# A change to a kernel

A Trainium2 kernel in raw Bass. Each change is traced through the code before it is run; then its result is given, and at the end why.

## The inputs

From the reference program:

~~~python
D_MODEL = 2048
BATCH = 1
SEQ = 256
DEPTH = 1
HEAD_DIM = 64
A_Q_HEADS = 12
A_KV_HEADS = 4
A_GROUP = A_Q_HEADS // A_KV_HEADS
WINDOW = 128
BLOCK = 128
B_HEADS = 12
C_HEADS = 4
C_HEAD_DIM = 128
MEM_TOKENS = 256
N_BRANCHES = 3
A_WIDTH = A_Q_HEADS * HEAD_DIM
A_KV_WIDTH = A_KV_HEADS * HEAD_DIM
B_WIDTH = B_HEADS * HEAD_DIM
C_WIDTH = C_HEADS * C_HEAD_DIM
EPS = 1e-6
NEG = -1e30
IN_SIZES = (A_WIDTH, A_KV_WIDTH, A_KV_WIDTH, A_WIDTH,
            B_WIDTH, B_WIDTH, B_WIDTH, B_WIDTH, B_HEADS,
            C_WIDTH, C_WIDTH,
            N_BRANCHES * D_MODEL)
IN_WIDTH = sum(IN_SIZES)
IN_OFFSETS = tuple(int(o) for o in np.cumsum(IN_SIZES)[:-1])
N_MEM = 256
CONV_WIDTH = D_MODEL // 2
CONV_K = 3
HG_HEADS = 8
HG_KEY_DIM = 128
HG_VAL_DIM = D_MODEL // 2 // HG_HEADS
HG_FWIDTH = HG_HEADS * HG_KEY_DIM
HG_VWIDTH = HG_HEADS * HG_VAL_DIM
HG_CHUNK = 64
LOG_TINY = 1e-30
MEM_HEADS = 4
MEM_HEAD_DIM = D_MODEL // 2 // MEM_HEADS
BRANCH_WIDTH = D_MODEL // 2
def setup_inputs(seed=0):
    out = dict(first_inputs(seed))
    for name, value in second_inputs(seed + 1).items():
        if name != "x":
            out[name + "_2"] = value
    return out
def setup_inputs(seed=0):
    import zlib
    import numpy as np
    out = dict(_drawn_inputs(seed))
    spreads = {}
    factors = {'norm_gain': 6.48,
     'mem_norm_gain': 8.0,
     'q_gain_a': 8.0,
     'k_gain_a': 8.0,
     'sinks_a': 54.904,
     'q_gain_b': 8.0,
     'k_gain_b': 8.0,
     'q_gain_c': 8.0,
     'k_gain_c': 8.0,
     'hg_norm_w_2': 200.0,
     'norm_mix_post_2': 104.276,
     'norm_mem_2': 200.0,
     'norm_ffn_pre_2': 77.742,
     'norm_ffn_post_2': 165.503,
     'conv_ffn_b_2': 200.0,
     'conv_mix_w_2': 4.508,
     'norm_mix_pre_2': 8.0,
     'mem_2': 2.878,
     'w_mem_kv_2': 2.872}
    for name, (base, spread) in spreads.items():
        noise = np.random.default_rng([zlib.crc32(name.encode()), seed]).standard_normal(out[name].shape)
        drawn = base * np.exp(spread * noise) if base else spread * noise
        out[name] = __import__('jax').numpy.asarray(drawn.astype(out[name].dtype))
    for name, factor in factors.items():
        out[name] = (out[name] * factor).astype(out[name].dtype)
    return out
~~~

## The kernel

This version passes the check below. Parts that the changes do not touch are left out, as marked.

~~~python
from contextlib import ExitStack
import numpy as np
import concourse.bass as bass
from concourse import mybir
F32 = mybir.dt.float32
F32R = mybir.dt.float32r
U8 = mybir.dt.uint8
ALU = mybir.AluOpType
ACT = mybir.ActivationFunctionType
AX = mybir.AxisListType.X
P = 128
D = 2048
S = 256
T = S // P
KT = D // P
NB = 512
# ... lines 17 to 20 left out
HD = 64
AH, AKV, AG = 12, 4, 3
BH = 12
CH, CD = 4, 128
AW, AKW, BW, CW = AH * HD, AKV * HD, BH * HD, CH * CD
# ... lines 26 to 30 left out
BR = D // 2
HH, HK = 8, 128
MH, MD = 4, 256
FF = 5632
FT = FF // P
# ... lines 36 to 39 left out
V_CONV, V_HG = (0, 80), (0, 104)
# ... lines 41 to 46 left out
def shape_constants():
# ... lines 48 to 51 left out
    before = own + P
# ... lines 53 to 69 left out
    def after(self, engine, step, it=0):
        n = self.steps[engine]
        return self.sems[engine], it * len(n) + n.index(step) + 1
    def mark(self, engine, step):
        n = self.steps[engine]
        assert n[self.place[engine]] == step, (n[self.place[engine]], step)
        self.place[engine] = (self.place[engine] + 1) % len(n)
        return self.sems[engine], 1
# ... lines 78 to 87 left out
FULL = [2] * (KT // 2)
def plan():
    gate_a = FULL + [2, 2, 1, 1]
    gate_c = FULL + [1, 1, 1, 1]
# ... lines 92 to 102 left out
    phases, before = {}, None
    for name, times, sizes, blocks in spec:
        before = Phase(name, times, sizes, before)
        before.blocks = blocks
        phases[name] = before
# ... lines 108 to 114 left out
):
    phases, chunks = plan()
    ctx = ExitStack()
    def sem(name):
        return ctx.enter_context(nc.semaphore(name))
    base = (nc.sbuf_base + 31) // 32 * 32
    names = set()
    def at(name, offset, shape, dt=F32):
        assert name not in names
        names.add(name)
        return nc.alloc_sbuf_tensor_at(name, [P, *shape], dt, offset=base + offset)
    CHUNK = 2 * NB * 4
    TK = S * 4
    RAW_AT, HI_AT, LO_AT = 0, RING * CHUNK, 2 * RING * CHUNK
    X_AT = 3 * RING * CHUNK
    CONST_AT = X_AT + 2 * KT * TK
    O_AT = CONST_AT + 11776
    W_AT = O_AT + 48 * TK
# ... lines 133 to 137 left out
    oh = at("oh", O_AT, [24, S], F32R)
    ol = at("ol", O_AT + 24 * TK, [24, S], F32R)
# ... lines 140 to 162 left out
    rnx = const("rnx", [T])
# ... lines 164 to 176 left out
    pb = at("pb", W_AT + 16384, [T, 4 * BW])
    pc = at("pc", W_AT + 40960, [T, 2 * CW])
# ... lines 179 to 182 left out
    y1 = at("y1", W_AT, [T, D])
# ... lines 184 to 187 left out
    a_kt = at("a_kt", W_AT + 45056, [2, S])
# ... lines 189 to 192 left out
    a_kn = at("a_kn", W_AT + 55296, [T, AKW])
# ... lines 194 to 217 left out
    hg = at("hg", W_AT, [4, T, BR])
    cv = at("cv", W_AT + 32768, [3, T, BR])
    mq = at("mq", W_AT + 57344, [T, BR])
# ... lines 221 to 223 left out
    d_q = at("d_q", O_AT + 18 * TK, [T, MD])
    d_k = at("d_k", O_AT + 20 * TK, [T, MD])
    d_qt = at("d_qt", O_AT + 22 * TK, [2, S])
    d_kt = at("d_kt", O_AT + 40 * TK, [2, S])
    d_p = at("d_p", O_AT + 42 * TK, [T, S])
    d_pt = at("d_pt", O_AT + 44 * TK, [T, S])
    qt = at("qt", W_AT + 32768, [HH, S])
    zt = at("zt", W_AT + 40960, [HH, S])
    H_AT = W_AT + 49152
    h_a = at("h_a", H_AT, [S])
    h_l = at("h_l", H_AT + 1024, [S])
    h_pre = at("h_pre", H_AT + 2048, [S])
    h_suf = at("h_suf", H_AT + 3072, [S])
    h_k = at("h_k", H_AT + 4096, [S])
    h_e = at("h_e", H_AT + 5120, [S])
    h_g = at("h_g", H_AT + 6144, [S])
    h_sc = at("h_sc", H_AT + 8192, [T, P])
    h_off = at("h_off", H_AT + 9216, [P])
    h_o = at("h_o", H_AT + 9728, [T, HK])
    h_ls = at("h_ls", H_AT + 10752, [S])
    h_d = at("h_d", H_AT + 11776, [S])
    y2 = at("y2", W_AT, [T, D])
    mix = at("mix", W_AT, [T, D])
    x2 = at("x2", W_AT + 16384, [T, D])
    gpost = at("gpost", W_AT + 32768, [D])
    F_W = W_AT + 40960
    f_g = at("f_g", F_W, [T, NB])
    f_v = at("f_v", F_W + 4096, [T, NB])
# ... lines 252 to 257 left out
    tp = [ctx.enter_context(nc.psum_tensor(f"tp{n}", [P, NB], F32)) for n in range(2)]
    sc = [ctx.enter_context(nc.psum_tensor(f"sc{n}", [P, NB], F32)) for n in range(2)]
# ... lines 260 to 284 left out
    win_prep = Stage(sem, "win_prep", pe=["k"], act=["sq", "rt", "silu", "k"], dve=["ms", "e", "r", "kn"])
# ... lines 286 to 296 left out
    fg = Stage(
        sem, "fg",
# ... lines 299 to 301 left out
    ub_split = Stage(sem, "ub_split", **split_steps(3))
    me_prep = Stage(sem, "me_prep", act=["sq0", "sq1", "rt", "silu"], dve=["ms0", "ms1", "e", "r"])
    me = Stage(sem, "me", pe=["qk", "s", "pt", "o"], act=["q", "k", "p", "pt"], dve=["qn", "kn", "m", "rd", "on", "u"])
    uc_split = Stage(sem, "uc_split", **split_steps(2))
# ... lines 306 to 311 left out
    ma = Stage(sem, "ma", pe=["q", "k", "s", "pt", "o"], act=["sq", "sk", "q", "k", "p", "pt"], dve=["m", "rd", "u"])
    ym_split = Stage(sem, "ym_split", **split_steps(4))
    hg_prep = Stage(sem, "hg_prep", pe=[f"t{n}" for n in range(8)], act=[f"t{n}" for n in range(8)] + ["silu"])
# ... lines 315 to 323 left out
    hr = Stage(
        sem, "hr", pe=["d"] + [f"s{n}" for n in LV] + ["s7", "o"],
        act=[f"e{k}{n}" for n in range(8) for k in "lr"] + ["off", "sq0", "sq1", "rt"],
        dve=hr_dve + ["e", "r", "on", "u"])
    yb_split = Stage(sem, "yb_split", **split_steps(4))
# ... lines 329 to 382 left out
    def stationary(name, block):
# ... lines 384 to 388 left out
        if name.startswith("gate"):
            if block == 0:
                return xh, xl, own
            first = {"gate_a": 16, "gate_b": 0, "gate_c": 6, "gate_conv": 0, "gate_mem": 16, "gate_hg": 8}[name]
# ... lines 393 to 401 left out
    def run(engine, name, body, first=None, last=None):
        ph = phases[name]
        begin, end = 0, ph.times
        if first or ph.c0 == 0:
            (first or body)(ph, 0)
            begin = 1
        if last:
            end -= 1
        if end - begin == 1:
            body(ph, begin)
        elif end > begin:
            with engine.Fori(begin, end) as i:
                body(ph, i)
        if last:
            last(ph, end)
    def late(side):
        return lambda i, j: side(i, j - 1)
# ... lines 419 to 422 left out
    def end_phase(engine, name, wait=True):
        engine.drain().then_inc(phase_end, 1)
        if wait:
            engine.wait_ge(*ended(name))
# ... lines 427 to 430 left out
        def rows(dst, vec, n, landed=in_const):
# ... lines 432 to 511 left out
    def _(pe):
        def mm(o, lhsT, rhs, start=True, stop=True):
            return nc.tensor.matmul(o, lhsT, rhs, start=start, stop=stop)
        def tr(o, in_):
            k = in_.shape[0]
            return nc.tensor.transpose(o, in_, ident[0:k, :])
        def chunk(ph, i, j, pos):
            blk, k0, size, last = pos
            pair = blk % 2
# ... lines 521 to 535 left out
        def stream(side, ready=None):
            def body(ph, i):
                for j, pos in enumerate(positions(ph)):
                    if ready:
                        ready(i, j)
                    chunk(ph, i, j, pos)
                    side(i, j)
            return body
        nothing = lambda i, j: None
        def split(st, src, ready, n, kts=None):
            bank = tp[n % 2]
            if n >= 2:
                pe.wait_ge(*st.after("dve", f"l{n - 2}"))
            if ready:
                pe.wait_ge(*ready)
            for kk in range(2):
                for t in range(T):
                    ins = tr(bank[:, kk * S + t * P:kk * S + (t + 1) * P], src(t, (2 * n + kk) * P))
            ins.then_inc(*st.mark("pe", f"t{n}"))
        def norm_split(st, src, n):
            split(st, src, st.after("dve", "n1"), n)
        def stepwise(st, src, ready, side):
# ... lines 558 to 563 left out
            def have(i, j):
                if i == 0 and j < BANKS:
                    pe.wait_ge(*st.after("dve", f"l{j}"))
            return stream(ahead, have)
        pe.wait_ge(in_first, 16 * 2)
        nc.tensor.transpose(sc[0][:, 0:KT], vrow[0:KT, V_NORM[0]], ident[0:KT, 0:KT]).then_inc(*setup.mark("pe", "vn"))
        def vectors(i, j):
            if i == 1 and j == 0:
                pe.wait_ge(in_const, 16 * N_CONST)
                pe.wait_ge(*setup.after("dve", "vn"))
                for g in range(3):
# ... lines 575 to 589 stand in the diff
                        ins = tr(tp[0][:, pair * S + t * P:pair * S + (t + 1) * P], a_qn[:, t, 2 * pair:2 * pair + 2, :].rearrange("p h d -> p (h d)"))
                ins.then_inc(*win.mark("pe", "q"))
# ... lines 592 to 608 left out
            if 6 <= j < 10:
                g = j - 6
                pe.wait_ge(*win.after("act", "p", i))
                if g >= 2:
                    pe.wait_ge(*win.after("act", f"pt{g - 2}", i))
# ... lines 614 to 621 stand in the diff
                for t in range(T):
                    for k in range(KT):
# ... lines 624 to 638 left out
            if j == 15:
                pe.wait_ge(*fg_prep.after("dve", "c"))
                for t in range(T):
                    ins = tr(sc[1][0:BH, t * P:(t + 1) * P], cq[:, t])
                ins.then_inc(*fg_prep.mark("pe", "ct"))
# ... lines 644 to 650 stand in the diff
                for what, src, bank in (("q", b_qn, tp[0]), ("k", b_kn, tp[1])):
                    pe.wait_ge(*fg.after("dve", f"{what}n", i))
                    for n, w in pairs:
                        for t in range(T):
                            ins = tr(bank[0:w, n * S + t * P:n * S + (t + 1) * P], src[:, t].rearrange("p h d -> p (h d)")[:, n * P:n * P + w])
                    ins.then_inc(*fg.mark("pe", what))
            if j in (1, 2):
                for g in ((0, 1) if j == 1 else (2,)):
                    pe.wait_ge(*fg.after("act", "k", i))
# ... lines 660 to 665 left out
            if 7 <= j < 10:
# ... lines 667 to 672 left out
                mm(o, b_pt[:, g % 2, 2], v(1), start=False).then_inc(*fg.mark("pe", f"o{g}"))
            if 6 <= j < 9:
                g = j - 6
                pe.wait_ge(*fg.after("act", "p", i))
                if g >= 2:
                    pe.wait_ge(*fg.after("act", f"pt{g - 2}", i))
# ... lines 679 to 690 stand in the diff
                for n, src in enumerate((c_qn, c_kn)):
                    for t in range(T):
                        ins = tr(tp[0][:, n * S + t * P:n * S + (t + 1) * P], src[:, t])
                ins.then_inc(*me.mark("pe", "qk"))
            if j == 2:
                pe.wait_ge(*me.after("act", "k", i))
                for t in range(T):
                    ins = mm(sc[0][:, t * S:(t + 1) * S], c_qt[:, t * P:(t + 1) * P], c_kt[:])
                ins.then_inc(*me.mark("pe", "s"))
            if j == 5:
                pe.wait_ge(*me.after("act", "p", i))
# ... lines 702 to 704 left out
                ins.then_inc(*me.mark("pe", "pt"))
            if j == 7:
                pe.wait_ge(*me.after("act", "pt", i))
                for t in range(T):
                    for m in range(T):
# ... lines 710 to 736 stand in the diff
                pe.wait_ge(*conv.after("dve", "u", i))
                for what, src, bank in (("u", u_st, tp[0]), ("b", cb_st, tp[1])):
                    for n in range(2):
                        for t in range(T):
                            ins = tr(bank[:, n * S + t * P:n * S + (t + 1) * P], src[:, t, n])
                    ins.then_inc(*conv.mark("pe", what))
            if j == 5:
                pe.wait_ge(*conv.after("dve", "y", i))
                for what, src, bank in (("q", d_q, tp[0]), ("k", d_k, tp[1])):
                    pe.wait_ge(*ma.after("act", f"s{what}", i))
# ... lines 747 to 757 left out
            if j == 10:
                pe.wait_ge(*ma.after("act", "p", i))
# ... lines 760 to 762 left out
                ins.then_inc(*ma.mark("pe", "pt"))
            if j == 12:
                pe.wait_ge(*ma.after("act", "pt", i))
                for t in range(T):
                    for m in range(T):
                        ins = mm(sc[1][:, t * MD:(t + 1) * MD], d_pt[:, m, t * P:(t + 1) * P],
# ... lines 769 to 778 stand in the diff
            for h in range(2):
                for t in range(T):
# ... lines 781 to 787 stand in the diff
                if j == 0:
                    pe.wait_ge(*hp.after("dve", "k", it))
                    for t in range(T):
                        ins = mm(sc[0][:, t * P:(t + 1) * P], h_k[:, t * P:(t + 1) * P],
                                 qt[:, bass.ds(it, 1), t * P:(t + 1) * P].rearrange("p a b -> p (a b)"))
# ... lines 793 to 806 left out
                if j == 9:
                    pe.wait_ge(*hr.after("act", "off", it))
                    pe.wait_ge(*hr.after("dve", "mk6", it))
                    v = lambda t: hg[:, 2, t, bass.ds(it * HK, HK)]
                    mm(sc[1][:, 0:HK], h_sc[:, 0], v(0))
                    mm(sc[1][:, HK:2 * HK], h_off[:], v(0), stop=False)
# ... lines 813 to 825 stand in the diff
        def ffn(i, at_, step):
            st, n = ("g", f_g) if step < 2 else ("v", f_v)
# ... lines 828 to 839 left out
                ffn(i, j, j - 1)
        run(pe, "ffn_first", stepwise(x2_split, lambda t, c: x2[:, t, c:c + P], lambda n: post1.after("dve", f"x{n // 2}"), nothing))
# ... lines 842 to 848 stand in the diff
        def go(o, in_, func=ACT.Copy, **kw):
            return nc.scalar.activation(o, in_, func, **kw)
        def convert(c, slot, size, uses):
            act.wait_ge(loaded[slot], 16 * uses)
            if not (isinstance(c, int) and c < RING):
                act.wait_ge(chunk_done, c - (RING - 1))
            go(hi[:, slot, 0:size], raw[:, slot, 0:size]).then_inc(hi_ready, 1)
        def stream(side, skip_last=False):
            def body(ph, i):
                for j in range(ph.n):
                    c = ph.chunk(i, j + LEAD)
                    if not (skip_last and j + LEAD >= ph.n):
                        slot = (ph.c0 + j + LEAD) % RING
                        size = ph.sizes[j + LEAD] if j + LEAD < ph.n else 2
                        convert(c, slot, size, i * (ph.n // RING) + ((ph.c0 + j + LEAD) // RING + 1))
                    side(i, j)
            return body
        def evacuate(ph, i, blk, dst, scale=None):
# ... lines 867 to 874 left out
        def split_hi(st, dst, n, gain=None):
            act.wait_ge(*st.after("pe", f"t{n}"))
            for kk in range(2):
                k = 2 * n + kk
                kw = dict(func=ACT.Identity, scale=vcol[:, gain[0], gain[1] + k:gain[1] + k + 1]) if gain else {}
                ins = go(dst(k), tp[n % 2][:, kk * S:(kk + 1) * S], **kw)
            ins.then_inc(*st.mark("act", f"h{n}"))
# ... lines 882 to 886 left out
        def scales(st, src, bank, r):
            def side(i, j):
                if i == 0 and 3 <= j < 7:
                    for n in (2 * j - 6, 2 * j - 5):
                        square(st, src, bank, n)
                if i == 0 and j == 7:
                    act.wait_ge(*st.after("dve", "e"))
                    go(r[:], r[:], ACT.Sqrt).then_inc(*st.mark("act", "rt"))
                    act.wait_ge(*st.after("dve", "r"))
            return side
        def stepwise(st, dst, gain=None):
            for n in range(2):
                split_hi(st, dst, n, gain)
            def side(i, j):
                if i == 0 and j + 2 < BANKS:
                    split_hi(st, dst, j + 2, gain)
# ... lines 903 to 911 left out
        def into(dst, scale):
            def side(i, j):
                blk = ends(ph_of[0], j)
                if blk is not None:
# ... lines 916 to 922 stand in the diff
                if before:
                    before(i, j)
                both(i, j)
# ... lines 926 to 932 stand in the diff
            convert(c, c, 2, 1)
        def a_side(i, j):
# ... lines 935 to 938 left out
        go_phase("a_proj", a_side, lambda t, i, b: pa[:, t, bass.ds(i * 2 * NB + b * NB, NB)],
                 before=scales(x_norm, lambda t: x_in[:, t], sc[1], rnx), scale=lambda b: rnx)
        end_phase(act, "a_proj")
        go(a_sq[:], pa[:, :, 0:AW + AKW], ACT.Square).then_inc(*win_prep.mark("act", "sq"))
# ... lines 943 to 951 stand in the diff
            if j == 4:
                act.wait_ge(*win.after("dve", "neg", i))
# ... lines 954 to 961 left out
            if 6 <= j < 10:
                g = j - 6
                act.wait_ge(*win.after("pe", f"pt{g}", i))
# ... lines 965 to 971 stand in the diff
        def c_side(i, j):
            if j == 0:
# ... lines 974 to 987 left out
            if j == 12:
                act.wait_ge(*fg_prep.after("dve", "a"))
                go(tf[:], tf[:], ACT.Exp, scale=-1.0).then_inc(*fg_prep.mark("act", "e"))
                act.wait_ge(*fg_prep.after("act", "e"))
                go(tf[:], tf[:], ACT.Ln, bias=1.0).then_inc(*fg_prep.mark("act", "l"))
            if 18 <= j < 21:
# ... lines 994 to 999 stand in the diff
                ph = ph_of[0]
                if j == KT // 2 - 1:
                    act.wait_ge(chunk_done, ph.chunk(i, j) + 1)
                    act.wait_ge(sig_free, i * T + (1 + T * gates_before))
                    for t in range(T):
                        kw = dict(scale=rnx[:, t:t + 1]) if name in ("gate_a", "gate_b", "gate_c") else {}
                        go(sig[:, t], acc[0][t][:], ACT.Sigmoid, **kw).then_inc(acc_free[0], 1)
                if more:
                    more(i, j)
            return side
        def forget(i, j):
# ... lines 1011 to 1016 left out
            if j == 4:
# ... lines 1018 to 1023 left out
                ins.then_inc(*fg.mark("act", "p"))
            if 6 <= j < 9:
                g = j - 6
                act.wait_ge(*fg.after("pe", f"pt{g}", i))
                if g >= 2:
                    act.wait_ge(*fg.after("pe", f"o{g - 2}", i))
# ... lines 1030 to 1037 stand in the diff
            go(me_sq[:], src[:, :, 0:CW], ACT.Square).then_inc(*me_prep.mark("act", f"sq{n}"))
        head_root(me_prep, 2 * CH)
        z3 = pc[:, :, CW:2 * CW]
        go(z3, z3, ACT.Silu).then_inc(*me_prep.mark("act", "silu"))
        def memory(i, j):
            if j == 0:
                act.wait_ge(*me.after("pe", "qk", i))
                go(c_qt[:], tp[0][:, 0:S], ACT.Identity, scale=gqk[:, 2:3]).then_inc(*me.mark("act", "q"))
                go(c_kt[:], tp[0][:, S:2 * S]).then_inc(*me.mark("act", "k"))
            if j == 3:
                act.wait_ge(*me.after("dve", "m", i))
                for t in range(T):
                    ins = go(c_p[:, t], sc[0][:, t * S:(t + 1) * S], ACT.Exp, bias=nmax[:, t:t + 1], accum_out=den[:, t:t + 1])
                ins.then_inc(*me.mark("act", "p"))
# ... lines 1052 to 1062 stand in the diff
            y1_hi(i, j)
            if j == 4:
                act.wait_ge(in_mem2, 16)
# ... lines 1066 to 1081 left out
        def hg_side(i, j):
# ... lines 1083 to 1091 left out
            if j == 5:
                for what, dst, bank in (("q", d_qt, tp[0]), ("k", d_kt, tp[1])):
                    act.wait_ge(*ma.after("pe", what, i))
                    go(dst[:].rearrange("p a b -> p (a b)"), bank[:]).then_inc(*ma.mark("act", what))
            if j == 8:
                act.wait_ge(*ma.after("dve", "m", i))
                for t in range(T):
                    ins = go(d_p[:, t], sc[0][:, t * S:(t + 1) * S], ACT.Exp, bias=nmax[:, t:t + 1], accum_out=den[:, t:t + 1])
                ins.then_inc(*ma.mark("act", "p"))
            if j == 10:
                act.wait_ge(*ma.after("pe", "pt", i))
                go(d_pt[:].rearrange("p a b -> p (a b)"), tp[0][:]).then_inc(*ma.mark("act", "pt"))
# ... lines 1104 to 1111 stand in the diff
            go(dst, sc[n % 2][:], ACT.Silu if n < 4 else ACT.Copy).then_inc(*hg_prep.mark("act", f"t{n}"))
        go(hg[:, 3], hg[:, 3], ACT.Silu).then_inc(*hg_prep.mark("act", "silu"))
        end_phase(act, "hg_prep")
# ... lines 1115 to 1117 left out
        def gates_of(it, j):
            if j == 8:
                act.wait_ge(*hp.after("dve", "a", it))
                go(h_l[:], h_a[:], ACT.Exp, scale=-1.0).then_inc(*hp.mark("act", "e1"))
# ... lines 1122 to 1131 left out
        def recur(first):
            def side(i, j):
# ... lines 1134 to 1147 left out
                if j == 9:
                    act.wait_ge(*hr.after("pe", "o", it))
                    for t in range(T):
                        go(h_e[:, 0:HK], sc[1][:, t * HK:(t + 1) * HK], ACT.Square, accum_out=ssk[:, t:t + 1]).then_inc(*hr.mark("act", f"sq{t}"))
# ... lines 1152 to 1154 left out
                if not (isinstance(it, int) and it == HH - 1):
                    gates_of(it + 1, j)
            return side
        for j in range(8, 11):
# ... lines 1159 to 1169 stand in the diff
            def side(i, j):
                ph = ph_of[0]
                blk = ends(ph, j)
                if blk is None:
                    return
                act.wait_ge(chunk_done, ph.chunk(i, j) + 1)
                if i or blk:
                    last = (i, blk - 1) if blk else (i - 1, ph.blocks - 1)
                    act.wait_ge(acc_free[last[1] % 2], 2 * ph.use(*last) + T)
                for t in range(T):
                    col = i * 2 + blk
                    go(dst[:, t, bass.ds(col * NB, NB)], acc[blk % 2][t][:]).then_inc(*st.mark("act", f"m{col}{t}"))
                    if t:
                        act.wait_ge(acc_free[blk % 2], 2 * ph.use(i, blk) + t)
                    go(sc[0][:], acc[blk % 2][t][:], ACT.Square, accum_out=ss4[:, t, bass.ds(col, 1)]).then_inc(acc_free[blk % 2], 1)
# ... lines 1185 to 1195 left out
        def ffn_up(first, ph):
            def side(i, j):
                if not first:
                    x2_scales(i, j)
                    x2_hi(i, j)
                if first and j == 3:
                    ffn_act(i)
                if first and j == 6:
                    ffn_hi(i)
                if j == 7:
                    ffn_ev(i, 0, ph)
                if j == 15:
                    ffn_ev(i, 1, ph)
                    act.drain().then_inc(*ffs.mark("act", "ev"))
# ... lines 1210 to 1227 left out
        stream(k, skip_last=True)(ph, 1)
# ... lines 1229 to 1231 left out
    def _(dve):
# ... lines 1233 to 1237 left out
        def stream(side, skip_last=False):
            def body(ph, i):
                for j in range(ph.n):
                    if not (skip_last and j + LEAD >= ph.n):
                        size = ph.sizes[j + LEAD] if j + LEAD < ph.n else 2
                        convert(ph.chunk(i, j + LEAD), (ph.c0 + j + LEAD) % RING, size)
                    side(i, j)
            return body
        nothing = lambda i, j: None
        def split_lo(st, dst, hi_of, n, gain=None):
            dve.wait_ge(*st.after("act", f"h{n}"))
            for kk in range(2):
                k = 2 * n + kk
                src, h = tp[n % 2][:, kk * S:(kk + 1) * S], hi_of(k).bitcast(F32)
                if gain:
                    g = vcol[:, gain[0], gain[1] + k:gain[1] + k + 1]
                    ins = v.scalar_tensor_tensor(dst(k), src, g, h, ALU.mult, ALU.subtract)
                else:
                    ins = v.tensor_tensor(dst(k), src, h, ALU.subtract)
            ins.then_inc(*st.mark("dve", f"l{n}"))
# ... lines 1258 to 1271 left out
        def scales(st, r):
            def side(i, j):
                if i == 0 and j == 6:
                    dve.wait_ge(*st.after("act", f"sq{4 * T - 1}"))
                    v.tensor_reduce(r[:], ss4[:], AX, ALU.add).then_inc(*st.mark("dve", "ms"))
                    dve.wait_ge(*st.after("dve", "ms"))
                    v.tensor_scalar(r[:], r[:], 1.0 / D, EPS, ALU.mult, ALU.add).then_inc(*st.mark("dve", "e"))
                if i == 0 and j == 7:
                    dve.wait_ge(*st.after("act", "rt"))
                    v.reciprocal(r[:], r[:]).then_inc(*st.mark("dve", "r"))
            return side
        def stepwise(st, dst, hi_of, gain=None):
            for n in range(2):
                split_lo(st, dst, hi_of, n, gain)
            def side(i, j):
                if i == 0 and j + 2 < BANKS:
                    split_lo(st, dst, hi_of, j + 2, gain)
# ... lines 1289 to 1325 left out
        def window(i, j):
# ... lines 1327 to 1365 left out
        def c_side(i, j):
# ... lines 1367 to 1390 left out
                v.tensor_scalar(ct[0:BH], sc[1][0:BH, 0:S], -1.0, None, ALU.mult).then_inc(*fg_prep.mark("dve", "ct"))
            if 18 <= j < 21:
# ... lines 1393 to 1398 stand in the diff
                    more(i, j)
                if j != ph.n - 1:
                    return
                dve.wait_ge(acc_free[0], 2 * ph.use(i, 0) + T)
                dve.wait_ge(chunk_done, ph.chunk(i, j) + 1)
                for t in range(T):
                    v.tensor_tensor(sig[:, t], sig[:, t], acc[1][t][:], ALU.mult).then_inc(acc_free[1], 1)
                for t in range(T):
                    dve.wait_ge(acc_free[1], 2 * ph.use(i, 1) + t + 1)
                    col = y[:, t, bass.ds(i * NB, NB)]
                    if first:
                        v.tensor_copy(col, sig[:, t]).then_inc(sig_free, 1)
                    else:
                        v.tensor_tensor(col, col, sig[:, t], ALU.add).then_inc(sig_free, 1)
            return side
        def forget(i, j):
            if j == -1:
                for what, dst, col, h0 in (("qn", b_qn, 0, 0), ("kn", b_kn, BW, BH)):
                    src = pb[:, :, bass.ds(i * AG * HD + col, AG * HD)].rearrange("p t (h d) -> p t h d", d=HD)
# ... lines 1418 to 1439 left out
            if j == 5:
                dve.wait_ge(*fg.after("act", "p", i))
                v.reciprocal(rden[:, 0:6], den[:, 0:6]).then_inc(*fg.mark("dve", "rd"))
            if j == 10:
                dve.wait_ge(*fg.after("pe", "o2", i))
                dve.wait_ge(*fg.after("dve", "rd", i))
                o = sc[0][:].rearrange("p (t c) -> p t c", t=T)[:, :, 0:AG * HD].rearrange("p t (g d) -> p t g d", d=HD)
                r = rden[:, 0:6].rearrange("p (g t) -> p t g", t=T)
                v.tensor_tensor(b_o[:], o, over(r, [P, T, AG, HD]), ALU.mult).then_inc(*fg.mark("dve", "on"))
                dve.wait_ge(*fg.after("dve", "on", i))
                z = pb[:, :, bass.ds(i * AG * HD + 3 * BW, AG * HD)].rearrange("p t (h d) -> p t h d", d=HD)
# ... lines 1451 to 1458 stand in the diff
        dve.wait_ge(*me_prep.after("dve", "ms1"))
        root_mean(me_prep, ssh[:, :, 0:2 * CH], 2 * CH, CD)
        def memory(i, j):
            if j == -1:
                dve.wait_ge(*me_prep.after("dve", "r"))
                for what, dst, src, h0 in (("qn", c_qn, pc, 0), ("kn", c_kn, mk1, CH)):
                    r = ssh[:, :, bass.ds(i + h0, 1)].to_broadcast([P, T, CD])
                    v.tensor_tensor(dst[:], src[:, :, bass.ds(i * CD, CD)], r, ALU.mult).then_inc(*me.mark("dve", what))
            if j == 2:
                dve.wait_ge(*me.after("pe", "s", i))
                v.tensor_reduce(nmax[:, 0:T], sc[0][:].rearrange("p (t m) -> p t m", t=T), AX, ALU.max, negate=True).then_inc(*me.mark("dve", "m"))
            if j == 4:
                dve.wait_ge(*me.after("act", "p", i))
                v.reciprocal(rden[:, 0:T], den[:, 0:T]).then_inc(*me.mark("dve", "rd"))
            if j == 7:
                dve.wait_ge(*me.after("pe", "o", i))
                dve.wait_ge(*me.after("dve", "rd", i))
                o = sc[1][:, 0:T * CD].rearrange("p (t d) -> p t d", t=T)
                v.tensor_tensor(c_qn[:], o, over(rden[:, 0:T], [P, T, CD]), ALU.mult).then_inc(*me.mark("dve", "on"))
# ... lines 1478 to 1488 stand in the diff
            ph = phases["out"]
            y1_lo(i, j)
# ... lines 1491 to 1494 left out
            blk, _, _, last = positions(ph)[j]
# ... lines 1496 to 1515 left out
        def hg_side(i, j):
# ... lines 1517 to 1539 left out
            if j == 7:
                dve.wait_ge(*ma.after("pe", "s", i))
                v.tensor_reduce(nmax[:, 0:T], sc[0][:].rearrange("p (t m) -> p t m", t=T), AX, ALU.max, negate=True).then_inc(*ma.mark("dve", "m"))
            if j == 9:
                dve.wait_ge(*ma.after("act", "p", i))
                v.reciprocal(rden[:, 0:T], den[:, 0:T]).then_inc(*ma.mark("dve", "rd"))
            if j == 12:
                dve.wait_ge(*ma.after("pe", "o", i))
                dve.wait_ge(*ma.after("dve", "rd", i))
                v.tensor_tensor(mq[:, :, bass.ds(i * MD, MD)], sc[1][:].rearrange("p (t d) -> p t d", t=T),
# ... lines 1550 to 1557 stand in the diff
            return w[:, :, 0], w[:, :, 1]
        def gates_of(it, j):
            z = zt[:, bass.ds(it, 1)].rearrange("p a b -> p (a b)")
            if j == 8:
                v.scalar_tensor_tensor(h_a[:], z, -1.0, z, ALU.mult, ALU.max).then_inc(*hp.mark("dve", "a"))
            if j == 9:
                dve.wait_ge(*hp.after("act", "l1", it))
                v.scalar_tensor_tensor(h_ls[:], z, 0.0, h_l[:], ALU.min, ALU.subtract).then_inc(*hp.mark("dve", "ls"))
# ... lines 1566 to 1579 left out
        def recur(first):
            def side(i, j):
# ... lines 1582 to 1607 left out
                if j == 9:
# ... lines 1609 to 1614 left out
                    v.tensor_tensor(h_o[:], o, over(ssk[:, 0:T], [P, T, HK]), ALU.mult).then_inc(*hr.mark("dve", "on"))
                    dve.wait_ge(*hr.after("dve", "on", it))
                    u = hg[:, 3, :, bass.ds(it * HK, HK)]
                    v.tensor_tensor(u, h_o[:], u, ALU.mult).then_inc(*hr.mark("dve", "u"))
                if not (isinstance(it, int) and it == HH - 1):
                    gates_of(it + 1, j)
            return side
        for j in range(8, 12):
            gates_of(0, j)
# ... lines 1624 to 1635 stand in the diff
            dve.wait_ge(*kept.after("act", f"m{b}{T - 1}"))
            part = src[:, :, b * NB:(b + 1) * NB]
            v.tensor_tensor(part, part, gain[:, b * NB:(b + 1) * NB].unsqueeze(1).to_broadcast([P, T, NB]), ALU.mult).then_inc(*st.mark("dve", f"w{b}"))
        def post(st, ph, src, res):
# ... lines 1640 to 1695 left out
        last = FT // 4 - 1
# ... lines 1697 to 1707 left out
        stream(down_side, skip_last=True)(ph, 1)
# ... lines 1709 to 1727 left out
~~~

## The check

Each version is built for the chip and then run in the instruction-level simulator with its race detector on. The run must end, and the outputs must be finite and agree with the reference within bounds. A version can fail by a data race, a semaphore race, a deadlock, NaN or inf, wrong values, a read of memory that it has not written, or a refusal by the build. The simulator fills memory that was never written with NaN and refuses most reads of bytes that still belong to an earlier tile.

## Change 1, to the kernel above

~~~diff
--- before.py
+++ after.py
@@ -575,15 +575,17 @@
                     ins = nc.tensor.transpose(sc[0][:, g * P:g * P + V_ROWS[g]], vrow[0:V_ROWS[g], g], ident[0:V_ROWS[g], 0:V_ROWS[g]])
                 ins.then_inc(*setup.mark("pe", "v"))
         run(pe, "a_proj", stepwise(x_split, lambda t, c: x_in[:, t, c:c + P], lambda n: (in_x[n // 4], 16), vectors))
-        end_phase(pe, "a_proj")
-        pe.wait_ge(*win_prep.after("dve", "kn"))
-        for t in range(T):
-            for pair in range(2):
-                ins = tr(tp[0][:, pair * S + t * P:pair * S + (t + 1) * P], a_kn[:, t, pair * P:(pair + 1) * P])
-        ins.then_inc(*win_prep.mark("pe", "k"))
-        pe.wait_ge(*win_prep.after("act", "k"))
+        end_phase(pe, "a_proj", wait=False)
         def window(i, j):
+            if isinstance(i, int) and j == -1:
+                pe.wait_ge(*win_prep.after("dve", "kn"))
+                for t in range(T):
+                    for pair in range(2):
+                        ins = tr(tp[0][:, pair * S + t * P:pair * S + (t + 1) * P], a_kn[:, t, pair * P:(pair + 1) * P])
+                ins.then_inc(*win_prep.mark("pe", "k"))
             if j == 0:
+                if isinstance(i, int):
+                    pe.wait_ge(*win_prep.after("act", "k"))
                 pe.wait_ge(*win.after("dve", "qn", i))
                 for t in range(T):
                     for pair in range(2):
@@ -614,8 +616,8 @@
                 for b in range(3):
                     ins = tr(tp[g % 2][:, b * P:(b + 1) * P], a_s[:, g, b])
                 ins.then_inc(*win.mark("pe", f"pt{g}"))
-        run(pe, "b_proj", stream(late(window)))
-        end_phase(pe, "b_proj")
+        run(pe, "b_proj", stream(late(window)), first=stream(late(window)))
+        end_phase(pe, "b_proj", wait=False)
         def c_side(i, j):
             if j == 0:
                 pe.wait_ge(*setup.after("dve", "wl"))
@@ -644,7 +646,7 @@
             if 18 <= j < 21:
                 split(ua_split, lambda t, c: pa[:, t, AW + 2 * AKW + c:AW + 2 * AKW + c + P], None, j - 18)
         run(pe, "c_proj", stream(c_side))
-        end_phase(pe, "c_proj")
+        end_phase(pe, "c_proj", wait=False)
         def forget(i, j):
             pairs = ((0, P), (1, HD))
             if j == 0:
@@ -679,12 +681,19 @@
                 for b in range(3):
                     ins = tr(tp[g % 2][:, b * P:(b + 1) * P], b_s[:, g, b])
                 ins.then_inc(*fg.mark("pe", f"pt{g}"))
+        def for_branch(st, src, ready, at_, side):
+            def both(i, j):
+                if j in at_:
+                    for n in (n for n, k in enumerate(at_) if k == j):
+                        split(st, src, ready, n)
+                side(i, j)
+            def have(i, j):
+                if j == KT // 2:
+                    pe.wait_ge(*st.after("dve", f"l{len(at_) - 1}"))
+            return stream(both, have)
         pe.wait_ge(*ua_split.after("dve", "l2"))
         run(pe, "gate_a", stream(late(forget)))
-        end_phase(pe, "gate_a")
-        for n in range(3):
-            split(ub_split, lambda t, c: pb[:, t, 3 * BW + c:3 * BW + c + P], None, n)
-        pe.wait_ge(*ub_split.after("dve", "l2"))
+        end_phase(pe, "gate_a", wait=False)
         def memory(i, j):
             if j == 0:
                 pe.wait_ge(*me.after("dve", "kn", i))
@@ -710,27 +719,33 @@
                         ins = mm(sc[1][:, t * CD:(t + 1) * CD], c_pt[:, m, t * P:(t + 1) * P],
                                  mk1[:, m, bass.ds(i * CD + CW, CD)], start=(m == 0), stop=(m == T - 1))
                 ins.then_inc(*me.mark("pe", "o"))
-        run(pe, "gate_b", stream(late(memory)))
-        end_phase(pe, "gate_b")
-        for n in range(2):
-            split(uc_split, lambda t, c: pc[:, t, CW + c:CW + c + P], None, n)
-        pe.wait_ge(*uc_split.after("dve", "l1"))
-        run(pe, "gate_c", stream(nothing))
+        def memory_first(i, j):
+            if j == 1:
+                pe.wait_ge(*ub_split.after("dve", "l0"))
+            if j == 6:
+                pe.wait_ge(*ub_split.after("dve", "l1"))
+            memory(i, j - 1)
+        run(pe, "gate_b", stream(late(memory)),
+            first=for_branch(ub_split, lambda t, c: pb[:, t, 3 * BW + c:3 * BW + c + P], fg.after("dve", "u", D // NB - 1),
+                             [0, 0, 4], memory_first))
+        end_phase(pe, "gate_b", wait=False)
+        run(pe, "gate_c", stream(nothing),
+            first=for_branch(uc_split, lambda t, c: pc[:, t, CW + c:CW + c + P], me.after("dve", "u", D // NB - 1), [0, 1], nothing))
         end_phase(pe, "gate_c", wait=False)
         def out_side(i, j):
             if 8 <= j < 16:
                 norm_split(norm_m2, lambda t, c: mem2_in[:, t, c:c + P], j - 8)
         run(pe, "out", stepwise(y1_split, lambda t, c: y1[:, t, c:c + P], lambda n: gate_used("gate_c", n // 2), out_side))
-        end_phase(pe, "out")
+        end_phase(pe, "out", wait=False)
         def mem2_side(i, j):
             if 6 <= j < 14:
                 norm_split(norm_x1, lambda t, c: x1n[:, t, c:c + P], j - 6)
         run(pe, "mem_kv_2", stream(mem2_side))
-        end_phase(pe, "mem_kv_2")
+        end_phase(pe, "mem_kv_2", wait=False)
         run(pe, "conv_proj", stream(nothing))
-        end_phase(pe, "conv_proj")
+        end_phase(pe, "conv_proj", wait=False)
         run(pe, "mq_proj", stream(nothing))
-        end_phase(pe, "mq_proj")
+        end_phase(pe, "mq_proj", wait=False)
         def hg_side(i, j):
             if j == 0:
                 pe.wait_ge(*conv.after("act", "cb", i))
@@ -769,10 +784,7 @@
                                  mv2[:, m, bass.ds(i * MD, MD)], start=(m == 0), stop=(m == T - 1))
                 ins.then_inc(*ma.mark("pe", "o"))
         run(pe, "hg_proj", stream(late(hg_side)))
-        end_phase(pe, "hg_proj")
-        for n in range(4):
-            split(ym_split, lambda t, c: mq[:, t, c:c + P], None, n)
-        pe.wait_ge(*ym_split.after("dve", "l3"))
+        end_phase(pe, "hg_proj", wait=False)
         for n in range(8):
             if n >= 2:
                 pe.wait_ge(*hg_prep.after("act", f"t{n - 2}"))
@@ -781,7 +793,7 @@
                     c = (2 * (n % 4) + h) * HK
                     ins = tr(sc[n % 2][:, h * S + t * P:h * S + (t + 1) * P], hg[:, n // 4, t, c:c + P])
             ins.then_inc(*hg_prep.mark("pe", f"t{n}"))
-        end_phase(pe, "hg_prep")
+        end_phase(pe, "hg_prep", wait=False)
         def recur(first):
             def side(i, j):
                 it = i + first
@@ -813,13 +825,12 @@
                     mm(sc[1][:, HK:2 * HK], h_sc[:, 1], v(1), start=False).then_inc(*hr.mark("pe", "o"))
             return side
         run(pe, "gate_conv", stream(recur(0)))
-        end_phase(pe, "gate_conv")
-        run(pe, "gate_mem", stream(recur(4)), last=stream(recur(4)))
-        end_phase(pe, "gate_mem")
-        for n in range(4):
-            split(yb_split, lambda t, c: hg[:, 3, t, c:c + P], None, n)
-        pe.wait_ge(*yb_split.after("dve", "l3"))
-        run(pe, "gate_hg", stream(nothing))
+        end_phase(pe, "gate_conv", wait=False)
+        run(pe, "gate_mem", stream(recur(4)), last=stream(recur(4)),
+            first=for_branch(ym_split, lambda t, c: mq[:, t, c:c + P], ma.after("dve", "u", HH // 2 - 1), [0, 1, 2, 3], recur(4)))
+        end_phase(pe, "gate_mem", wait=False)
+        run(pe, "gate_hg", stream(nothing),
+            first=for_branch(yb_split, lambda t, c: hg[:, 3, t, c:c + P], hr.after("dve", "u", HH - 1), [0, 1, 2, 3], nothing))
         end_phase(pe, "gate_hg", wait=False)
         run(pe, "out_2", stepwise(y2_split, lambda t, c: y2[:, t, c:c + P], lambda n: gate_used("gate_hg", n // 2), nothing))
         end_phase(pe, "out_2", wait=False)
@@ -842,7 +853,7 @@
         run(pe, "ffn_up", stream(ffn_side))
         for step in range(4):
             ffn(FT // 4 - 1, 0, step)
-        end_phase(pe, "ffn_up")
+        end_phase(pe, "ffn_up", wait=False)
         run(pe, "ffn_down", stream(nothing))
     @block_ctx.scalar
     def _(act):
@@ -916,7 +927,7 @@
                     evacuate(ph_of[0], i, blk, lambda t: dst(t, i, blk), scale(blk))
             return side
         ph_of = [None]
-        def go_phase(name, side=None, dst=None, skip_last=False, peel_last=False, before=None, scale=lambda b: None):
+        def go_phase(name, side=None, dst=None, skip_last=False, peel_first=False, peel_last=False, before=None, scale=lambda b: None):
             ph_of[0] = phases[name]
             both = into(dst, scale) if dst else (lambda i, j: None)
             def all_(i, j):
@@ -926,7 +937,7 @@
                 if side:
                     side(i, j)
             body = stream(all_, skip_last)
-            run(act, name, body, last=body if peel_last else None)
+            run(act, name, body, first=body if peel_first else None, last=body if peel_last else None)
         act.wait_ge(*setup.after("dve", "vn"))
         x_hi = stepwise(x_split, lambda k: xh[:, k], V_NORM)
         for c in range(LEAD):
@@ -943,9 +954,10 @@
         head_root(win_prep, AH + AKV)
         z = pa[:, :, AW + 2 * AKW:A_COLS]
         go(z, z, ACT.Silu).then_inc(*win_prep.mark("act", "silu"))
-        act.wait_ge(*win_prep.after("pe", "k"))
-        go(a_kt[:].rearrange("p a b -> p (a b)"), tp[0][:]).then_inc(*win_prep.mark("act", "k"))
         def window(i, j):
+            if isinstance(i, int) and j == -1:
+                act.wait_ge(*win_prep.after("pe", "k"))
+                go(a_kt[:].rearrange("p a b -> p (a b)"), tp[0][:]).then_inc(*win_prep.mark("act", "k"))
             if j == 0:
                 act.wait_ge(*win.after("pe", "q", i))
                 go(a_qt[:].rearrange("p a b -> p (a b)"), tp[0][:], ACT.Identity, scale=gqk[:, 0:1]).then_inc(*win.mark("act", "q"))
@@ -965,7 +977,8 @@
                 if g >= 2:
                     act.wait_ge(*win.after("pe", f"o{g - 2}", i))
                 go(a_pt[:, g % 2].rearrange("p b k -> p (b k)"), tp[g % 2][:, 0:3 * P]).then_inc(*win.mark("act", f"pt{g}"))
-        go_phase("b_proj", late(window), lambda t, i, b: pb[:, t, bass.ds(i * 2 * NB + b * NB, NB)], scale=lambda b: rnx)
+        go_phase("b_proj", late(window), lambda t, i, b: pb[:, t, bass.ds(i * 2 * NB + b * NB, NB)], scale=lambda b: rnx,
+                 peel_first=True)
         end_phase(act, "b_proj")
         def c_dst(t, i, b):
             return (pc if b < 2 else mk1)[:, t, (b % 2) * NB:(b % 2 + 1) * NB]
@@ -994,6 +1007,14 @@
                 split_hi(ua_split, lambda k: oh[:, 16 + k], j - 18)
         go_phase("c_proj", c_side, c_dst, scale=lambda b: rnx if b < 2 else None)
         end_phase(act, "c_proj")
+        def for_branch(st, dst, at_, side, gain=None):
+            def both(i, j):
+                if isinstance(i, int) and i == 0 and j in at_:
+                    for n in (n for n, k in enumerate(at_) if k == j):
+                        split_hi(st, dst, n, gain)
+                if side:
+                    side(i, j)
+            return both
         def gate_side(name, more=None):
             gates_before = GATES.index(name) * (D // NB)
             def side(i, j):
@@ -1030,8 +1051,6 @@
                 go(b_pt[:, g % 2].rearrange("p b k -> p (b k)"), tp[g % 2][:, 0:3 * P]).then_inc(*fg.mark("act", f"pt{g}"))
         go_phase("gate_a", gate_side("gate_a", late(forget)))
         end_phase(act, "gate_a")
-        for n in range(3):
-            split_hi(ub_split, lambda k: oh[:, k], n)
         for n, src in enumerate((pc, mk1)):
             if n:
                 act.wait_ge(*me_prep.after("dve", "ms0"))
@@ -1052,11 +1071,9 @@
             if j == 5:
                 act.wait_ge(*me.after("pe", "pt", i))
                 go(c_pt[:].rearrange("p a b -> p (a b)"), tp[1][:]).then_inc(*me.mark("act", "pt"))
-        go_phase("gate_b", gate_side("gate_b", late(memory)))
+        go_phase("gate_b", gate_side("gate_b", for_branch(ub_split, lambda k: oh[:, k], [0, 0, 4], late(memory))), peel_first=True)
         end_phase(act, "gate_b")
-        for n in range(2):
-            split_hi(uc_split, lambda k: oh[:, 6 + k], n)
-        go_phase("gate_c", gate_side("gate_c"))
+        go_phase("gate_c", gate_side("gate_c", for_branch(uc_split, lambda k: oh[:, 6 + k], [0, 1], None)), peel_first=True)
         end_phase(act, "gate_c", wait=False)
         y1_hi = stepwise(y1_split, lambda k: oh[:, OUT_SLOTS[k]])
         def out_side(i, j):
@@ -1104,8 +1121,6 @@
         act.wait_ge(out_x1, 16)
         go_phase("hg_proj", late(hg_side), lambda t, i, b: hg[:, i, t, b * NB:(b + 1) * NB])
         end_phase(act, "hg_proj")
-        for n in range(4):
-            split_hi(ym_split, lambda k: oh[:, 16 + k], n)
         for n in range(8):
             act.wait_ge(*hg_prep.after("pe", f"t{n}"))
             dst = (qt if n < 4 else zt)[:, 2 * (n % 4):2 * (n % 4) + 2].rearrange("p a b -> p (a b)")
@@ -1159,11 +1174,10 @@
             gates_of(0, j)
         go_phase("gate_conv", gate_side("gate_conv", recur(0)))
         end_phase(act, "gate_conv")
-        go_phase("gate_mem", gate_side("gate_mem", recur(4)), peel_last=True)
+        go_phase("gate_mem", gate_side("gate_mem", for_branch(ym_split, lambda k: oh[:, 16 + k], [0, 1, 2, 3], recur(4))),
+                 peel_first=True, peel_last=True)
         end_phase(act, "gate_mem")
-        for n in range(4):
-            split_hi(yb_split, lambda k: oh[:, 8 + k], n, V_HG)
-        go_phase("gate_hg", gate_side("gate_hg"))
+        go_phase("gate_hg", gate_side("gate_hg", for_branch(yb_split, lambda k: oh[:, 8 + k], [0, 1, 2, 3], None, V_HG)), peel_first=True)
         end_phase(act, "gate_hg", wait=False)
         y2_hi = stepwise(y2_split, lambda k: oh[:, OUT2_SLOTS[k]])
         def keep(st, dst):
@@ -1393,6 +1407,14 @@
                 split_lo(ua_split, lambda k: ol[:, 16 + k], lambda k: oh[:, 16 + k], j - 18)
         run(dve, "c_proj", stream(c_side))
         end_phase(dve, "c_proj")
+        def for_branch(st, dst, hi_of, at_, side, gain=None):
+            def both(i, j):
+                if isinstance(i, int) and i == 0 and j in at_:
+                    for n in (n for n, k in enumerate(at_) if k == j):
+                        split_lo(st, dst, hi_of, n, gain)
+                if side:
+                    side(i, j)
+            return both
         def gate_side(ph, y, first, more=None):
             def side(i, j):
                 if more:
@@ -1451,8 +1473,6 @@
                 v.tensor_tensor(z, b_o[:], z, ALU.mult).then_inc(*fg.mark("dve", "u"))
         run(dve, "gate_a", stream(gate_side(phases["gate_a"], y1, True, late(forget))))
         end_phase(dve, "gate_a")
-        for n in range(3):
-            split_lo(ub_split, lambda k: ol[:, k], lambda k: oh[:, k], n)
         for n in range(2):
             dve.wait_ge(*me_prep.after("act", f"sq{n}"))
             v.tensor_reduce(ssh[:, :, n * CH:(n + 1) * CH], me_sq[:].rearrange("p t (h d) -> p t h d", d=CD), AX, ALU.add).then_inc(*me_prep.mark("dve", f"ms{n}"))
@@ -1478,11 +1498,13 @@
                 dve.wait_ge(*me.after("dve", "on", i))
                 z = pc[:, :, bass.ds(i * CD + CW, CD)]
                 v.tensor_tensor(z, c_qn[:], z, ALU.mult).then_inc(*me.mark("dve", "u"))
-        run(dve, "gate_b", stream(gate_side(phases["gate_b"], y1, False, late(memory))))
+        body = stream(gate_side(phases["gate_b"], y1, False, for_branch(
+            ub_split, lambda k: ol[:, k], lambda k: oh[:, k], [0, 0, 4], late(memory))))
+        run(dve, "gate_b", body, first=body)
         end_phase(dve, "gate_b")
-        for n in range(2):
-            split_lo(uc_split, lambda k: ol[:, 6 + k], lambda k: oh[:, 6 + k], n)
-        run(dve, "gate_c", stream(gate_side(phases["gate_c"], y1, False)))
+        body = stream(gate_side(phases["gate_c"], y1, False, for_branch(
+            uc_split, lambda k: ol[:, 6 + k], lambda k: oh[:, 6 + k], [0, 1], None)))
+        run(dve, "gate_c", body, first=body)
         end_phase(dve, "gate_c", wait=False)
         y1_lo = stepwise(y1_split, lambda k: ol[:, OUT_SLOTS[k]], lambda k: oh[:, OUT_SLOTS[k]])
         def out_side(i, j):
@@ -1550,8 +1572,6 @@
                                 over(rden[:, 0:T], [P, T, MD]), ALU.mult).then_inc(*ma.mark("dve", "u"))
         run(dve, "hg_proj", stream(late(hg_side)))
         end_phase(dve, "hg_proj")
-        for n in range(4):
-            split_lo(ym_split, lambda k: ol[:, 16 + k], lambda k: oh[:, 16 + k], n)
         end_phase(dve, "hg_prep")
         def halves(tensor, s):
             w = tensor.rearrange("p (n two s) -> p n two s", two=2, s=s)
@@ -1624,12 +1644,13 @@
         dve.wait_ge(sig_free, 1)
         run(dve, "gate_conv", stream(gate_side(phases["gate_conv"], y2, True, recur(0))))
         end_phase(dve, "gate_conv")
-        body = stream(gate_side(phases["gate_mem"], y2, False, recur(4)))
-        run(dve, "gate_mem", body, last=body)
+        body = stream(gate_side(phases["gate_mem"], y2, False, for_branch(
+            ym_split, lambda k: ol[:, 16 + k], lambda k: oh[:, 16 + k], [0, 1, 2, 3], recur(4))))
+        run(dve, "gate_mem", body, first=body, last=body)
         end_phase(dve, "gate_mem")
-        for n in range(4):
-            split_lo(yb_split, lambda k: ol[:, 8 + k], lambda k: oh[:, 8 + k], n, V_HG)
-        run(dve, "gate_hg", stream(gate_side(phases["gate_hg"], y2, False)))
+        body = stream(gate_side(phases["gate_hg"], y2, False, for_branch(
+            yb_split, lambda k: ol[:, 8 + k], lambda k: oh[:, 8 + k], [0, 1, 2, 3], None, V_HG)))
+        run(dve, "gate_hg", body, first=body)
         end_phase(dve, "gate_hg", wait=False)
         y2_lo = stepwise(y2_split, lambda k: ol[:, OUT2_SLOTS[k]], lambda k: oh[:, OUT2_SLOTS[k]])
         def gain_block(st, kept, src, gain, b):
~~~

### Trace

1. Hunks in order.
- PE a_proj/window: `end_phase` loses its wait; the `win_prep` transpose (a_kn to tp[0]) moves into `window` at j = -1.
- PE b_proj is peeled; b_proj, c_proj and gate_a lose their waits.
- PE `for_branch` is new; `ub_split` (at [0,0,4]) and `uc_split` ([0,1]) move into gate_b and gate_c, through tp[0]/tp[1].
- out, mem_kv_2, conv_proj and mq_proj lose their waits.
- hg_proj and hg_prep lose theirs; the `ym_split` block and its `l3` wait leave the space between them.
- gate_conv and gate_mem lose waits; `ym_split` and `yb_split` move into gate_mem and gate_hg.
- ffn_up loses its wait.
- ACT and DVE get `peel_first`/`first=body` and matching `for_branch` helpers; they keep their phase waits.

2. Does the win_prep move fire once, on all engines? b_proj fills 3072 columns at 1024 per trip, so 3 trips. PE and ACT peel trip 0, leaving 1..2 in a Fori with a register index. `isinstance(i, int)` is true on trip 0 only. PE at j = -1 waits `kn`, writes tp[0], marks `k`; ACT waits for it and copies to a_kt. PE at window j = 0 waits `win_prep.after("act", "k")` before rewriting tp[0]. That line closes it.

3. Can PE's early increments of `phase_end` satisfy another engine's wait falsely? To finish phase k+1, PE needs that phase's late chunks converted by ACT and DVE, which happens after both pass the wait of phase k. hg_prep has no chunks, but its t7 waits ACT `t5`, and ACT reaches `t5` only past ended(hg_proj). The threshold for hg_proj is already met before PE adds again. Counts hold.

4. gate_b, trip 0. At j = 0, t0 goes to tp[0] and t1 to tp[1], after `fg.after("dve", "u", 3)`. At j = 1 `l0` is awaited before memory(0) writes tp[0]. memory(2), at j = 3, waits `me` act `k`, so the ACT reads of tp[0] are done before t2 writes it at j = 4; t2 also waits `l0`. At j = 6 `l1` is awaited before memory(5) writes tp[1]. At j = 8 `l2` is awaited before the second block's stationary tiles. Trip 1's memory(0) may then reuse tp[0]. ACT and DVE issue splits at 0, 0, 4 and then the late side, the same order as PE. No cycle appears.

5. gate_c: t0 and t1 wait `me.after("dve", "u", 3)`; that follows the last ACT copies from both tp banks. The block at j = 8 waits `l1`. Destinations oh[6..9] are written by ACT only after it waits for gate_b. Ordered.

6. mem_kv_2 to conv_proj: are xh/xl tiles ready without the phase wait? norm_x1 splits run at j = 6..13. PE itself waited for l0..l5. Tiles 12..15 are read at chunks 6 and 7 of conv_proj, whose conversions DVE and ACT issue after the whole of mem_kv_2 if the lead is at most 6; LEAD is bounded by the ring. The chunk waits themselves are in left-out lines. Nothing printed goes against this.

7. hg_proj to hg_prep. PE's remaining code is:
`end_phase(pe, "hg_proj", wait=False)`, then `for n in range(8): if n >= 2: pe.wait_ge(*hg_prep.after("act", f"t{n - 2}"))`, then `tr(sc[n % 2][...], hg[:, n // 4, t, c:c + P])`. So t0 writes sc[0] and t1 writes sc[1] with no wait at all. Previously the phase wait, and also the `ym_split` wait on `l3`, stood in front of both.
Who last used these banks? Trip 3: memory-attention scores in sc[0] are read by DVE `m` and ACT `p`. PE waited `ma.after("act", "p", i)` at side j = 10, and ACT `p` waited `m`. For these users sc[0] is clear.
sc[1]: side j = 12 (stream position 13, through `late`) issues `mm(sc[1][:, t * MD:(t + 1) * MD], ...)` and increments `o`. DVE then waits `ma` `o` and runs `v.tensor_tensor(mq[...], sc[1][:]..., ...)`, incrementing `u`, at its position 13. PE never waits for `u` of trip 3 before t1. The only such wait now is the ready argument of `ym_split` in gate_mem, two phases later.

8. Could something else order t1 behind that `u`? PE's remaining work is chunks 14 and 15, a drain and t0. The drain covers PE's own work. Neither chunk starts an accumulator block if the trip is two blocks of eight. Conversion of chunk j + LEAD is issued before `side(i, j)` on DVE. With LEAD of 2 or more, chunk 15 was converted at position 13 or sooner, ahead of `u`, so its readiness says nothing about `u`. Only LEAD = 1 would put conversion of chunk 15 at position 14, behind `u`. The LEAD value is left out; the prologue loop `for c in range(LEAD)` and a ring dividing 12 and 16 chunks suggest more than one.
The Trainium skill's PSUM page makes a TensorE write against a VectorE access on the same bank and quadrant a collision unless a semaphore orders them. Both accesses cover all 128 partitions, and t1 overwrites columns that `u` may still read.

9. The source of those transposes: hg index 0 and 1 were evacuated on trips 0 and 1, and later accumulator reuse follows those evacuations. No missing producer there.

10. gate_mem and gate_hg: times 4 with first and last peeled leaves 1..2. `ym_split` waits `u` of trip 3, and each t2, t3 waits l0, l1; the block at j = 8 waits `l3`. oh[16..23] covers the old d_q, d_k and d_qt, dead by then for ACT, which kept its waits. `yb_split` waits `hr` `u` 7. The recur lines that choose banks are partly left out; the printed ones use sc, not tp. ffn_down's stationary ordering lies in lines left out.

11. Weighing: the branch splits carry their own waits and no deadlock or wrong operand was found. The unguarded place is PE t1 of hg_prep writing sc[1] while DVE's final `ma` `u` may read it. Timing could well keep the values right, but the race detector looks for an ordering, and the printed code has none unless LEAD is 1. The forecast is a data race on PSUM bank sc[1].

Verdict before the run: it fails with a data race (chance of passing: 19 in 100).

### Result

The version failed with a data race.

~~~text
PsumBankConflict: PSUM bank conflict (core 0): PE WRITE(sc1) and the earlier DVE READ(sc1) both use PSUM bank 7, partitions 0-31, and nothing orders them: the earlier instruction is DVE instruction #827 and engine PE is only synchronized with DVE instructions through #825.
Prior Instruction I-14606 : DVE TensorTensor out=[dt.float32@mq_128_set:R[DVE_tmp_14611][[2048, 128], [1024, 2], [1, 256]]] in=[dt.float32@sc1_set:[[512, 128], [1, 512]], dt.float32@rden_79_set:[[8, 128], [1, 2], [0, 256]]] op=AluOpType.mult  update:S[ma_dve]++1
Current Instruction I-6706 :  PE Matmult out=[dt.float32@sc1_set:[[512, 128], [1, 128]]] in=[dt.float32@kc_60_set:[[908, 128], [1, 128]], dt.float32@hg_126_set+256:[[8192, 128], [1, 128]]] start_tensor_calc=True stop_tensor_calc=True is_transpose=True tile_size=(128, 128) tile_position=(0, 0) 
~~~

## Trying a fix

Step 7 found this: the current Matmult reads `hg` at +256, which is t1's first transpose, and DVE #827, writing `mq`, is the trip-3 `u` read of `sc1`. PE reaches only #825. PE needs that `u` before hg_prep.

~~~diff
--- before.py
+++ after.py
@@ -786,4 +786,5 @@
         run(pe, "hg_proj", stream(late(hg_side)))
         end_phase(pe, "hg_proj", wait=False)
+        pe.wait_ge(*ma.after("dve", "u", HH // 2 - 1))
         for n in range(8):
             if n >= 2:
~~~

The wait puts t1 behind the last `ma` read of `sc[1]`. DVE needs only PE's earlier `o` to reach `u`, so no cycle forms, and no count changes. hg_prep's t6 and t7 are ordered before gate_conv through ACT and DVE. What remains is a second fault in later phases: the banks of the left-out recurrence lines against the `ym_split` transposes, or ffn_down's operands. The printed lines show neither, so passing is likely. Chance of passing: 79 in 100.

The patched version failed with a data race.

~~~text
RaceCondition: Single-core race (core 0)
READ(mq_128) without proper synchronization with prior op WRITE(h_d_151) which is DVE instruction #1095, but this READ is only synchronized with DVE instructions through #1088.
Prior Instruction I-14929 : DVE TensorScalarPtr wait:S[hp_dve]>=R[DVE_tmp_14926] out=[dt.float32@h_d_151_set:[[256, 128], [1, 256]]] in=[dt.float32@h_d_151_set:[[256, 128], [1, 256]], -1, dt.float32@h_d_151_set:[[256, 128], [1, 256]]] op0=AluOpType.mult reverse0=False op1=AluOpType.max reverse1=False apply_transpose=False is_tensor_scalar_addr=False is_scalar_tensor_tensor=True is_tensor_tensor_scan=False negate_second_output=False  update:S[hp_dve]++1
[cut]
~~~

### A second try, on top of the first

The first fault is gone: no bank conflict on `sc1` is reported, and another, which it hid, shows. The message is cut before its current instruction. `mq` starts at `W_AT` + 57344 and takes 8192 bytes, to 65536. `H_AT` is `W_AT` + 49152, so `h_d`, at `H_AT` + 11776, takes 60928 to 61952, inside `mq`; `h_sc`, `h_off`, `h_o` and `h_ls`, from 57344 on, lie there too. The recurrence writes them from before gate_conv on. Change 1 moved the `ym_split` reads of `mq` into gate_mem, after those writes, so a wait alone would only order a read of overwritten data. The reads must come before the gates. Only this branch's move is undone; new offsets would rest on left-out allocations. `yb_split` reads `hg[:, 3]`, clear of these buffers.

~~~diff
--- before.py
+++ after.py
@@ -787,4 +787,7 @@
         end_phase(pe, "hg_proj", wait=False)
         pe.wait_ge(*ma.after("dve", "u", HH // 2 - 1))
+        for n in range(4):
+            split(ym_split, lambda t, c: mq[:, t, c:c + P], None, n)
+        pe.wait_ge(*ym_split.after("dve", "l3"))
         for n in range(8):
             if n >= 2:
@@ -828,6 +831,5 @@
         run(pe, "gate_conv", stream(recur(0)))
         end_phase(pe, "gate_conv", wait=False)
-        run(pe, "gate_mem", stream(recur(4)), last=stream(recur(4)),
-            first=for_branch(ym_split, lambda t, c: mq[:, t, c:c + P], ma.after("dve", "u", HH // 2 - 1), [0, 1, 2, 3], recur(4)))
+        run(pe, "gate_mem", stream(recur(4)), last=stream(recur(4)))
         end_phase(pe, "gate_mem", wait=False)
         run(pe, "gate_hg", stream(nothing),
@@ -1123,4 +1125,6 @@
         go_phase("hg_proj", late(hg_side), lambda t, i, b: hg[:, i, t, b * NB:(b + 1) * NB])
         end_phase(act, "hg_proj")
+        for n in range(4):
+            split_hi(ym_split, lambda k: oh[:, 16 + k], n)
         for n in range(8):
             act.wait_ge(*hg_prep.after("pe", f"t{n}"))
@@ -1176,6 +1180,5 @@
         go_phase("gate_conv", gate_side("gate_conv", recur(0)))
         end_phase(act, "gate_conv")
-        go_phase("gate_mem", gate_side("gate_mem", for_branch(ym_split, lambda k: oh[:, 16 + k], [0, 1, 2, 3], recur(4))),
-                 peel_first=True, peel_last=True)
+        go_phase("gate_mem", gate_side("gate_mem", recur(4)), peel_last=True)
         end_phase(act, "gate_mem")
         go_phase("gate_hg", gate_side("gate_hg", for_branch(yb_split, lambda k: oh[:, 8 + k], [0, 1, 2, 3], None, V_HG)), peel_first=True)
@@ -1574,4 +1577,6 @@
         run(dve, "hg_proj", stream(late(hg_side)))
         end_phase(dve, "hg_proj")
+        for n in range(4):
+            split_lo(ym_split, lambda k: ol[:, 16 + k], lambda k: oh[:, 16 + k], n)
         end_phase(dve, "hg_prep")
         def halves(tensor, s):
@@ -1646,7 +1651,6 @@
         run(dve, "gate_conv", stream(gate_side(phases["gate_conv"], y2, True, recur(0))))
         end_phase(dve, "gate_conv")
-        body = stream(gate_side(phases["gate_mem"], y2, False, for_branch(
-            ym_split, lambda k: ol[:, 16 + k], lambda k: oh[:, 16 + k], [0, 1, 2, 3], recur(4))))
-        run(dve, "gate_mem", body, first=body, last=body)
+        body = stream(gate_side(phases["gate_mem"], y2, False, recur(4)))
+        run(dve, "gate_mem", body, last=body)
         end_phase(dve, "gate_mem")
         body = stream(gate_side(phases["gate_hg"], y2, False, for_branch(
~~~

All `mq` reads now finish before ACT and DVE leave hg_prep, hence before the `h_` writes. PE waits `u` before t0 and `l3` before hg_prep, and all three engines run the four splits in the same order, so no count changes and no cycle forms. The other branch moves and dropped phase waits stay. The remaining risk is a later fault in gate_hg, or in ffn_down, whose operand order lies in left-out lines. Chance of passing: 84 in 100.

The patched version passed the check.

The pass confirms both orders: `u` before PE's next work, and the `mq` reads before the `h_` writes; the patched version was not run on a chip. It cures both faults and gives up the overlap of `ym_split` with gate_mem and gate_mem's first-trip peeling. "The reads must come before the gates" is too strong: moving the five `h_` tensors off `mq` to free bytes would also do. No run tested the hunks apart.

## Why change 1 failed

The rule that decides the first fault is on the Trainium skill's PSUM page: a TensorE write and a VectorE read on one bank and quadrant must be ordered by semaphore. Before the change, the phase wait of hg_proj and the wait for `l3` gave that order. On a chip nothing holds the transpose back. An overlap raises PSUM_COLLISION and can give wrong data, and an early overwrite feeds the multiply transposed values. Whether the timing meets on a chip is not run.

The second fault has another rule: tensors placed over the same bytes may not be live together. Before the change, `ym_split` had read `mq` and PE had waited for `l3` ahead of hg_prep, so `mq` was dead when the recurrence began to write there.

The trace in hindsight. The forecast was right, by the right cause. Step 7 decided it: t1 of hg_prep writes sc[1] with no wait for trip 3's `u`. Step 6 is right that "PE itself waited for l0..l5": for j = 13 the split has n = 7, and with `if n >= 2` waiting for `l{n - 2}` the splits n = 2..7 wait l0..l5. Tiles 12..15 come from l6 and l7, which the step rests on chunk conversions, in left-out lines.

Steps 10 and 11 missed a fault, which the first try's run then showed: they clear the moved `ym_split` without checking that its source `mq` survives until gate_mem. The first try's forecast missed it too, though the printed offsets give it. Step 10 is also wrong that gate_hg has its last trip peeled: its `run` takes only `first`, so trips 1..3 stay in the loop. The 1..2 holds for gate_mem alone, and neither fault came from this. Step 6 and the LEAD argument of step 8 rested on left-out lines; the result settles the second, since #827 was unordered.

To carry over. When a phase-wide wait and a split block are taken from one engine, list for each PSUM bank it writes next the last access, read or write, on every other engine, and find the semaphore wait that still covers that access. When a read is moved later, list also every tensor placed over the bytes of its source, and check that none is written before the new place.
